# A change to a kernel

A Trainium2 kernel in raw Bass. Each change is traced through the code before it is run; then its result is given, and at the end why.

## The inputs

From the reference program:

~~~python
D_MODEL = 1024
BATCH = 1
SEQ = 512
DEPTH = 2
GRID_W = 64
CTX_LEN = 256
EPS = 1e-6
ROPE_BASE = 10000.0
NEG_INF = -1e30
D_MIX = D_MODEL
GROUP_W = D_MIX // 4
MLA_HEADS = 4
MLA_NOPE = 64
MLA_ROPE = 32
MLA_V = GROUP_W // MLA_HEADS
MLA_Q_RANK = D_MODEL // 4
MLA_KV_RANK = D_MODEL // 8
Q_BLOCK = 128
FN_W = GROUP_W
FN_GROUPS = 4
NA_HEADS = 4
NA_HD = GROUP_W // NA_HEADS
NA_WIN_H = 8
NA_WIN_W = 16
NA_QCOL = 16
NA_KCOL = NA_QCOL + NA_WIN_W
CV_W = GROUP_W
CV_K = 31
D_FF = 4 * D_MODEL
IN_WIDTHS = (MLA_Q_RANK, MLA_KV_RANK, MLA_ROPE, GROUP_W, GROUP_W, GROUP_W, FN_W, 2 * CV_W)
D_IN = MLA_Q_RANK + MLA_KV_RANK + MLA_ROPE + 3 * GROUP_W + FN_W + 2 * CV_W
kernel_name = "hybrid_mla_fnet_natten_conformer_dit"
_drawn_inputs = setup_inputs
def setup_inputs(seed: int = 0) -> dict:
    key = jax.random.key(seed)
    ks = iter(jax.random.split(key, 32))
    def nrm(shape, scale):
        return jax.random.normal(next(ks), shape, jnp.float32) * scale
    def gain(shape):
        return 1.0 + nrm(shape, 0.05)
    L = DEPTH
    return {
        "x": nrm((BATCH, SEQ, D_MODEL), 1.0),
        "c": nrm((BATCH, D_MODEL), 1.0),
        "ctx": nrm((BATCH, CTX_LEN, D_MODEL), 1.0),
        "c_ctx": nrm((D_MODEL,), 1.0),
        "w_mod": nrm((L, D_MODEL, 6 * D_MODEL), 0.5 * D_MODEL ** -0.5),
        "b_mod": nrm((L, 6 * D_MODEL), 0.01),
        "norm1_g": gain((L, D_MODEL)),
        "norm2_g": gain((L, D_MODEL)),
        "w_in": nrm((L, D_MODEL, D_IN), D_MODEL ** -0.5),
        "mla_q_norm": gain((L, MLA_Q_RANK)),
        "mla_w_uq": nrm((L, MLA_Q_RANK, MLA_HEADS * (MLA_NOPE + MLA_ROPE)), MLA_Q_RANK ** -0.5),
        "mla_kv_norm": gain((L, MLA_KV_RANK)),
        "mla_w_ukv": nrm((L, MLA_KV_RANK, MLA_HEADS * (MLA_NOPE + MLA_V)), MLA_KV_RANK ** -0.5),
        "na_rpb": nrm((L, NA_HEADS, 2 * NA_WIN_H - 1, 2 * NA_WIN_W - 1), 0.5),
        "cv_w_dw": nrm((L, CV_K, CV_W), CV_K ** -0.5),
        "cv_b_dw": nrm((L, CV_W), 0.01),
        "cv_ln_g": gain((L, CV_W)),
        "cv_ln_b": nrm((L, CV_W), 0.01),
        "w_out": nrm((L, D_MIX, D_MODEL), D_MIX ** -0.5),
        "w_ff1": nrm((L, D_MODEL, D_FF), D_MODEL ** -0.5),
        "w_ff2": nrm((L, D_FF, D_MODEL), D_FF ** -0.5),
        "final_g": gain((D_MODEL,)),
    }
def setup_inputs(seed=0):
    import zlib
    import numpy as np
    out = dict(_drawn_inputs(seed))
    spreads = {}
    factors = {'ctx': 3.145,
     'b_mod': 2.688,
     'norm1_g': 5.208,
     'mla_q_norm': 8.0,
     'mla_w_uq': 2.798,
     'mla_kv_norm': 8.0,
     'na_rpb': 7.895,
     'cv_b_dw': 8.0,
     'cv_ln_g': 7.353,
     'cv_ln_b': 8.0}
    for name, (base, spread) in spreads.items():
        noise = np.random.default_rng([zlib.crc32(name.encode()), seed]).standard_normal(out[name].shape)
        drawn = base * np.exp(spread * noise) if base else spread * noise
        out[name] = __import__('jax').numpy.asarray(drawn.astype(out[name].dtype))
    for name, factor in factors.items():
        out[name] = (out[name] * factor).astype(out[name].dtype)
    return out
~~~

## The kernel

This version passes the check below. Parts that the changes do not touch are left out, as marked.

~~~python
from contextlib import ExitStack
import concourse.bass as bass
from concourse import mybir
F32 = mybir.dt.float32
F32R = mybir.dt.float32r
ACT = mybir.ActivationFunctionType
ALU = mybir.AluOpType
AX_X = mybir.AxisListType.X
P = 128
D = 1024
KT = D // P
LAT, CTX = 512, 256
T = LAT + CTX
LAYERS = 2
ROWS, COLS = 8, 64
HEADS = 4
HD = 64
FFC = 4
TAPS, HALO = 31, 15
CTX0 = HALO + LAT + HALO
PADW = CTX0 + CTX + 2 * HALO
CONVW = PADW - 2 * HALO
# ... lines 23 to 27 left out
PB, PG1, PG2, PQN, PKVN, PCW, PCB, PLG, PLB = 0, 48, 56, 64, 66, 67, 129, 131, 133
PL = 135
PC = LAYERS * PL
PF = PC + 2 * KT
PE_ = PF + KT
NPAR = PE_ + 1
# ... lines 34 to 39 stand in the diff
    for i in range(16):
        order += [("in", 0, i)] + m0[2 * i:2 * i + 2]
    order += [("out", 0, i) for i in range(8)]
    m1 = [("mod", 1, c, s) for c in range(12) for s in range(4)]
    for j in range(FFC):
        k = 12 * j
# ... lines 46 to 68 left out
def trunk(nc, x, panels, par, w_uq, w_ukv, bias, rope, dft, dft_ch, out):
    ctx = ExitStack()
    with ctx:
        base = (nc.sbuf_base + 31) // 32 * 32
        places = {}
        def at(name, shape, dt, offset):
            places[name] = offset
            return nc.alloc_sbuf_tensor_at(name, shape, dt, offset=base + offset)
        top = [0]
        def new(name, shape, dt=F32, size=None):
            n = 4
            for s in shape[1:]:
                n *= s
            o = top[0]
            top[0] += ((size or n) + 31) // 32 * 32
            return at(name, shape, dt, o)
        ROW = T * 4
        X = new("X", [P, KT, T])
        HHI = new("HHI", [P, KT, T], F32R)
        HLO = new("HLO", [P, KT, T], F32R)
        CHI = new("CHI", [P, KT, T], F32R)
        CLO = new("CLO", [P, KT, T], F32R)
        RAW = new("RAW", [P, RAWS, 1024])
        WLO = at("WLO", [P, RAWS, 1024], F32R, places["RAW"])
        WHI = new("WHI", [P, RAWS, 1024], F32R)
        YPAD = new("YPAD", [P, 2, PADW])
        NAQ = new("NAQ", [P, 2, T])
        NAK = new("NAK", [P, 2, T])
# ... lines 97 to 103 stand in the diff
        PAR = new("PAR", [P, NPAR])
        MODT = new("MODT", [P, LAYERS, 48, 2])
        AC = new("AC", [P, LAYERS, 2, KT, 2])
        CW = new("CW", [P, KT, P], F32R)
        CSILU = new("CSILU", [P, KT, 2])
        MODROW = new("MODROW", [P, 512])
        MT = new("MT", [P, 4, 2])
        NMX = new("NMX", [P, 2, 24])
        SUM = new("SUM", [P, 2, 24])
        RIN = new("RIN", [P, 2, 24])
        assert base + top[0] <= nc.sbuf_usable_end, (base + top[0], nc.sbuf_usable_end)
        h0 = places["HHI"]
        QT = at("QT", [P, HEADS, T], F32, h0)
        KTT = at("KTT", [P, HEADS, T], F32, h0 + 4 * ROW)
        VM = at("VM", [P, 6, 256], F32, h0 + 8 * ROW)
        VN = at("VN", [P, 9, 256], F32, h0 + 10 * ROW)
        PEXP = at("PEXP", [P, 3, T], F32, h0 + 13 * ROW)
        DFT = at("DFT", [P, 2, 1024], F32, h0 + 13 * ROW)
        c0, l0 = places["CHI"], places["CLO"]
        QA = at("QA", [P, 2, T], F32, l0)
        WUQ = at("WUQ", [P, 2, 512], F32, l0 + 2 * ROW)
# ... lines 125 to 131 stand in the diff
        SQQ = at("SQQ", [P, 2, T], F32, c0 + 2 * ROW)
        AB = [at("AB0", [P, 6, 256], F32, c0 + 2 * ROW), at("AB1", [P, 6, 256], F32, l0 + 2 * ROW)]
# ... lines 134 to 140 stand in the diff
        HT = at("HT", [P, 2, T], F32, places["NAK"])
        SQ = at("SQ", [P, 2, T], F32, places["CACC"])
        RELU = at("RELU", [P, 2, T], F32, places["NAQ"])
        SQF = at("SQF", [P, 2, T], F32, places["NAK"])
        PTM = [at("PTM0", [P, 6, LAT], F32, places["NAQ"]), at("PTM1", [P, 6, LAT], F32, places["BM"])]
        CTMP = at("CTMP", [P, T], F32, places["CS"])
        OUTT = at("OUTT", [P, 2, LAT], F32, places["NAK"])
        PS = ctx.enter_context(nc.psum_tensor("PS", [P, 8 * 512], F32))
        G = [PS[:, 0:1024], PS[:, 1024:2048]]
        bank = [PS[:, 512 * b:512 * (b + 1)] for b in range(8)]
        STAT = PS[:, 2048:2048 + T]
        MODACC, MODTP = bank[7], bank[6]
        def sem(name):
# ... lines 154 to 160 stand in the diff
        mod_row, mod_tp, mod_part, mod_done = (
            sem(n) for n in ("mod_row", "mod_tp", "mod_part", "mod_done"))
        ac_ready = sem("ac_ready")
        sq_ready, sq_used, ln_done, rstd_ready, xn_ready, hhi_ready, hlo_ready = (
            sem(n) for n in
            ("sq_ready", "sq_used", "ln_done", "rstd_ready", "xn_ready", "hhi_ready",
             "hlo_ready"))
# ... lines 168 to 177 stand in the diff
        (mean_done, cen_done, csq_done, var_done, cln_done, crstd_done, cn_done) = per_layer(
            "mean_done", "cen_done", "csq_done", "var_done", "cln_done", "crstd_done", "cn_done")
        def per_att(n):
            return [[sem(f"{n}_{a}_l{k}") for a in ("na", "mla")] for k in L2]
        (s_ready, s_bias, nm_ready, exp_done, ri_ready, pn_ready, t_ready, pt_ready, pt_used) = (
            per_att(n) for n in ("s_ready", "s_bias", "nm_ready", "exp_done", "ri_ready", "pn_ready", "t_ready",
                                 "pt_ready", "pt_used"))
        hid_hi, hid_lo = per_layer("hid_hi", "hid_lo")
        out_ready, out_sent = sem("out_ready"), [sem("out_sent0"), sem("out_sent1")]
        def pcol(l, c, n=1):
            return PAR[:, l * PL + c:l * PL + c + n]
# ... lines 189 to 193 left out
        G_IN = [0]
        JOBS = [["kn0", "kn1", "kn2", "kn3", "vm0", "vm1", "q0", "q1", "q2", "q3", "vn0", "vn1", "vn2"]
# ... lines 196 to 200 left out
        G_IN.append(G_FF[0] + 64)
        G_JOB.append(G_IN[1] + 16)
# ... lines 203 to 206 left out
        def units(l, a):
# ... lines 208 to 211 left out
            return [u for h in range(HEADS) for u in
                    [(h, q, False) for q in range(4)] + ([(h, q, True) for q in range(2)] if l == 0 else [])]
        def n_att(l):
            return len(units(l, 0)), len(units(l, 1))
        S_RING, T_RING, P_RING = [3, 2], [2, 1], 3
        def s_at(a, u, n):
            return PS[:, (512, 1024)[a] * (u % S_RING[a]):][:, 0:n]
        def t_at(a, u, n):
# ... lines 220 to 226 stand in the diff
        block = ctx.enter_context(nc.Block())
        @block.sync
        def _(sp):
            def load(i, p, n):
                sp.dma_start(RAW[:, i, :], panels[p, :, :]).then_inc(raw_in[i], 16)
# ... lines 232 to 255 left out
            sp.dma_start(CS[64:P, :], rope).then_inc(rope_in[0], 16)
            sp.dma_start(BM[:], bias[0]).then_inc(bias_in[0], 16)
            stream(RAWS, P_IN[0] + 8 - RAWS)
            for l in L2:
# ... lines 260 to 262 left out
                sp.dma_start(WUQ[:], w_uq[l]).then_inc(wu_in[l], 16)
                sp.dma_start(WUKV[:], w_ukv[l]).then_inc(wu_in[l], 16)
                stream(P_IN[l] + 8, P_FF[l] + 6 - P_IN[l] - 8)
                if l == 0:
                    sp.wait_ge(cat_lo[0], 8)
                    sp.dma_start(BM[:], bias[1]).then_inc(bias_in[1], 16)
                    sp.dma_start(CS[64:P, :], rope).then_inc(rope_in[1], 16)
# ... lines 270 to 276 left out
        def _(act):
# ... lines 278 to 285 left out
            def square(k, kt, w, n):
                act.wait_ge(g_free[n % 2], n // 2 + 1)
# ... lines 288 to 295 left out
            def modulate(k, l, n, w):
                act.wait_ge(ac_ready, 2 * l + n + 1)
                for kt in range(KT):
# ... lines 299 to 301 left out
                    for v, (a, b) in enumerate(spans(w)):
# ... lines 303 to 305 left out
                        last = act.activation(HHI[:, kt, a:b], XN[:, kt % 2, a:b], ACT.Identity, bias=sh, scale=ac)
                    last.then_inc(hhi_ready, 1)
            def cat_tile(l, f, pieces):
                if f:
                    act.wait_ge(cat_lo[l], f)
                c = CAT_ORDER[f]
                for a, b, src, func, kw, perm in pieces:
                    for dst in (CTMP[:, a:b], CHI[:, c, a:b]):
                        if perm:
                            dst = dst.rearrange("p (c r) -> p c r", r=ROWS)
                        last = act.activation(dst, src, func, **kw)
# ... lines 317 to 323 stand in the diff
                    act.wait_ge(nm_ready[l][a], u + 1)
                    if u >= P_RING:
                        act.wait_ge(t_ready[l][a], u - P_RING + 1)
                    act.activation(PEXP[:, u % P_RING, 0:n], s_at(a, u, n), ACT.Exp, bias=NMX[:, a, u:u + 1],
                                   scale=(1.0, MLA_SCALE)[a], accum_out=SUM[:, a, u:u + 1]).then_inc(
                        exp_done[l][a], 1)
                def turned(u):
                    h, q, c = us[u]
                    act.wait_ge(t_ready[l][a], u + 1)
                    if a == 0:
                        n = CTX if c else LAT
                        if u >= P_RING:
                            act.wait_ge(pt_used[l][a], u - P_RING + 1)
                        dst = PTN[:, u % P_RING, 0:n // P, :]
                        src = t_at(a, u, n).rearrange("p (t q) -> p t q", q=P)
                    else:
                        n = CTX if c else T
# ... lines 341 to 346 left out
                def finish(hh):
                    act.wait_ge(pt_used[l][a], (hh + 1) * (len(us) // 2 if a == 0 else 4 if l == 0 else 2))
                    pieces = [(0, LAT, av_at(a, 0), ACT.Copy, {}, False)]
                    if l == 0:
                        pieces.append((LAT, T, av_at(a, 1)[:, 0:CTX], ACT.Copy, {}, False))
                    cat_tile(l, f + hh, pieces)
# ... lines 353 to 359 stand in the diff
                    if 0 <= s - lag < len(us):
# ... lines 361 to 369 stand in the diff
                    for a, b in spans(w):
# ... lines 371 to 387 stand in the diff
                split_hi(p, p)
            act.wait_ge(x_in, 16)
            for c in range(4):
                for s in range(4):
                    p = 4 * c + s
# ... lines 393 to 399 left out
            for l in L2:
# ... lines 401 to 404 left out
                for idx, (kind, i) in enumerate(IN_STEPS[l]):
# ... lines 406 to 411 left out
                    tile, n = TILES[i], G_IN[l] + i
# ... lines 413 to 417 left out
                    free = g_free[n % 2]
                    ct = int(tile[-1]) if tile[-1].isdigit() else 0
                    if tile[0] == "a":
                        act.activation(CACC[:, ct, 0:wt], src, ACT.Copy).then_inc(free, 1)
                    elif tile[0] == "g":
                        if ct:
                            act.wait_ge(glu_done[l], 1)
                        act.activation(SIG[:, 0:wt], src, ACT.Sigmoid).then_inc(free, 1)
                    elif tile == "kv":
# ... lines 427 to 434 left out
                    if tile == "f0":
                        act.wait_ge(kv_stat[l], 1)
                        act.activation(RKV[:], STAT, ACT.Ln, bias=EPSC, scale=1.0 / 128).then_inc(kv_ln[l], 1)
                        act.wait_ge(kv_ln[l], 1)
                        act.activation(RKV[:], RKV[:], ACT.Exp, scale=-0.5).then_inc(kv_rstd[l], 1)
                    if tile == "nq0":
                        act.wait_ge(q_stat[l], 1)
                        rq = SQQ[:, 0, 0:w]
                        act.activation(rq, STAT[:, 0:w], ACT.Ln, bias=EPSC, scale=1.0 / 256).then_inc(q_ln[l], 1)
                        act.wait_ge(q_ln[l], 1)
# ... lines 445 to 448 left out
                for h in range(HEADS):
                    last = act.activation(KTT[64:96, h, :], KRT[64:96, :], ACT.Copy)
                last.then_inc(kt_ready[l], 1)
                for i, job in enumerate(JOBS[l]):
                    n = G_JOB[l] + i
                    if job[:2] == "ab":
                        continue
                    act.wait_ge(job_done, JD[l] + i + 1)
                    j = int(job[-1])
                    free = g_free[n % 2]
                    if job[:2] == "kn":
                        act.activation(KTT[0:64, j, :], G[n % 2][0:64, 0:T], ACT.Copy).then_inc(free, 1)
                    elif job[0] == "q":
                        act.activation(QT[0:64, j, 0:w], G[n % 2][0:64, 0:w], ACT.Copy).then_inc(q_nope[l], 1)
                    else:
# ... lines 464 to 469 stand in the diff
                    act.dma_start(DFT[:, s % 2, :], dft[s]).then_inc(dft_in[l][s % 2], 16)
                for ct in range(2):
                    n = G_DFT[l] + ct
                    act.wait_ge(job_done, JD[l] + len(JOBS[l]) + ct + 1)
# ... lines 474 to 480 stand in the diff
                for m in range(KT):
                    split_hi((P_OUT[l] + m + AHEAD) % RAWS, P_OUT[l] + m + AHEAD)
                    if m:
                        square(k, m - 1, w, G_OUT[l] + m - 1)
                square(k, KT - 1, w, G_OUT[l] + KT - 1)
                rstd(k, w)
                modulate(k, l, 1, w)
                def chunk(l, j, last_chunk):
                    w = T if l == 0 else LAT
                    steps = FF_STEPS[l]
                    for idx, (kind, i) in enumerate(steps):
# ... lines 492 to 501 left out
                        if i < KT:
# ... lines 503 to 505 left out
                            act.activation(RELU[:, i % 2, 0:w], G[n % 2][:, 0:w], ACT.Relu).then_inc(
                                g_free[n % 2], 1)
                            act.wait_ge(g_free[n % 2], j * KT + (n // 2 + 1))
# ... lines 509 to 519 left out
        def _(pe):
            def three(dst, wk, k_slot, hi, lo, kt, w, start, stop):
                wcol = slice(wk * P, (wk + 1) * P)
                for wt, xt, first, last in ((WHI, hi, True, False), (WHI, lo, False, False), (WLO, hi, False, True)):
                    for a, b in spans(w):
                        mm = pe.matmul(dst[:, a:b], wt[:, k_slot, wcol], xt[:, kt, a:b], start=start and first,
                                       stop=stop and last)
# ... lines 527 to 551 left out
            def attention(l, a):
                us = units(l, a)
                per = len(us) // 2
                def scores(u):
# ... lines 556 to 558 left out
                    q0 = (LAT if c else 0) + q * P
                    if a == 0:
                        hp = slice(HD * (h % 2), HD * (h % 2) + HD)
                        lhs = NAQ[hp, h // 2, q0:q0 + P]
                        keys = [(0, LAT, T)] if c else [(0, WINDOW0[q], WINDOW0[q] + 256), (256, LAT, T)]
                        src = [(o, NAK[hp, h // 2, x0:x1]) for o, x0, x1 in keys]
                    else:
                        lhs = QT[0:96, h, q0:q0 + P]
# ... lines 567 to 572 left out
                def turn(u):
                    h, q, c = us[u]
                    n = (CTX if c else (LAT, T)[a]) // P
                    pe.wait_ge(pn_ready[l][a], u + 1)
                    if u >= T_RING[a]:
                        pe.wait_ge(pt_ready[l][a], u - T_RING[a] + 1)
                    tp = t_at(a, u, n * P)
                    for t in range(n):
                        mm = pe.transpose(tp[:, t * P:(t + 1) * P], PEXP[:, u % P_RING, t * P:(t + 1) * P], IDENT[:])
                    mm.then_inc(t_ready[l][a], 1)
                def values(u):
# ... lines 584 to 590 stand in the diff
                        tiles = {0: [0, 1], 1: [6, 7], 2: [7, 8], 3: [2, 3]}[q] + [4, 5]
                    dst = av_at(0, int(c))[HD * (h % 2):HD * (h % 2) + HD, q * P:(q + 1) * P]
                    for t, vt in enumerate(tiles):
                        mm = pe.matmul(dst, VN[:, vt, HD * h:HD * h + HD], PTN[:, u % P_RING, t, :],
                                       start=(t == 0), stop=(t == len(tiles) - 1))
                    mm.then_inc(pt_used[l][0], 1)
                def values_head(u):
# ... lines 598 to 601 left out
                    if h >= 2:
                        pe.wait_ge(cat_hi[l], 7)
                    tiles = [4, 5] if c else range(6)
                    n = CTX if c else LAT
                    src = PTC[:, h % 2, :, :] if c else PTM[h % 2]
                    dst = av_at(1, int(c))[HD * (h % 2):HD * (h % 2) + HD, 0:n]
                    for t, vt in enumerate(tiles):
                        mm = pe.matmul(dst, VM[:, vt, HD * h:HD * h + HD], src[:, t, :], start=(t == 0),
                                       stop=(t == len(tiles) - 1))
                    mm.then_inc(pt_used[l][1], 1)
                la, lb = 2, 3
# ... lines 613 to 628 stand in the diff
                        mm = pe.matmul(STAT[:, a:b], ONES[:], CACC[:, ct, a + s:b + s], start=(ct == 0), stop=(ct == 1))
# ... lines 630 to 641 stand in the diff
                for s in range(4):
                    p = 4 * c + s
                    pe.wait_ge(lo_done, p + 1)
                    if s == 0 and c:
                        pe.wait_ge(mod_row, c)
                    mm = mod_panel(p % RAWS, s)
# ... lines 648 to 651 left out
            for l in L2:
                w = T if l == 0 else LAT
                k = 2 * l
                for idx, (kind, i) in enumerate(IN_STEPS[l]):
# ... lines 656 to 664 left out
                    n = G_IN[l] + i
                    if n >= 2:
                        pe.wait_ge(g_free[n % 2], n // 2)
                    wt = width(l, TILES[i])
# ... lines 669 to 675 left out
                    if TILES[i] == "q1":
                        pe.wait_ge(*in_sq(l, "kv"))
                        for a, b in spans(T):
                            mm = pe.matmul(STAT[:, a:b], ONES[:], RKV[:, a:b], start=True, stop=True)
                        mm.then_inc(kv_stat[l], 1)
                    if TILES[i] == "f1":
                        pe.wait_ge(*in_sq(l, "q1"))
                        pe.wait_ge(kv_ln[l], 1)
                        for ct in range(2):
                            for a, b in spans(w):
                                mm = pe.matmul(STAT[:, a:b], ONES[:], SQQ[:, ct, a:b], start=(ct == 0), stop=(ct == 1))
# ... lines 687 to 692 stand in the diff
                    n = G_JOB[l] + i
                    j = int(job[-1])
                    pe.wait_ge(g_free[n % 2], n // 2)
                    dst = G[n % 2]
                    if job[:2] == "kn":
                        for a, b in spans(T):
                            mm = pe.matmul(dst[0:64, a:b], WUKV[:, 64 * j:64 * j + 64], KVA[:, a:b], start=True, stop=True)
                    elif job[:2] == "vm":
# ... lines 701 to 703 left out
                    elif job[0] == "q":
# ... lines 705 to 710 left out
                    elif job[:2] == "vn":
# ... lines 712 to 716 left out
                                                  IDENT[:])
                    else:
                        if j == 0:
                            pe.wait_ge(const_in, 16)
                        for ct in range(2):
# ... lines 722 to 727 stand in the diff
                for s in range(4):
                    pe.wait_ge(dft_in[l][s % 2], 16 * (s // 2 + 1))
                    for ct in range(2):
                        for cs in range(2):
                            mm = pe.matmul(G[(n + ct) % 2][:, 0:LAT], AB[ct][:, s, cs * P:(cs + 1) * P],
                                           DFT[:, s % 2, cs * 512:(cs + 1) * 512], start=(s == 0 and cs == 0),
                                           stop=(s == 3 and cs == 1))
                        if l == 1 and s == 3:
                            mm.then_inc(job_done, 1)
                    if l == 0 or s < 3:
                        mm.then_inc(dft_used[l], 1)
                if l == 0:
                    pe.wait_ge(dft_in[l][0], 48)
                    for ct in range(2):
                        for s in range(2):
                            for cs in range(2):
                                mm = pe.matmul(G[(n + ct) % 2][:, LAT:T], AB[ct][:, 4 + s, cs * P:(cs + 1) * P],
# ... lines 745 to 753 stand in the diff
                    p, n = P_OUT[l] + m, G_OUT[l] + m
                    pe.wait_ge(lo_done, p + 1)
                    pe.wait_ge(g_free[n % 2], n // 2)
                    for f, kt in enumerate(CAT_ORDER):
                        if m == 0:
# ... lines 759 to 765 left out
                def chunk(l, j, last_chunk):
                    w = T if l == 0 else LAT
                    steps = FF_STEPS[l]
                    for idx, (kind, i) in enumerate(steps):
# ... lines 770 to 779 left out
                        pe.wait_ge(g_free[n % 2], j * 8 + n // 2)
# ... lines 781 to 801 left out
        def _(dve):
# ... lines 803 to 806 left out
            def mod_finish(l, c, cc):
# ... lines 808 to 810 left out
                for v in range(2):
                    last = dve.tensor_tensor(MT[:, :, v], tp[:, :, v], b, ALU.add)
                last.then_inc(mod_part, 1)
                dve.wait_ge(mod_part, c + 1)
                for v in range(2):
                    last = dve.tensor_tensor(MODT[:, l, bass.ds(4 * cc, 4), v], tp[:, :, 2 + v], MT[:, :, v], ALU.add)
                last.then_inc(mod_done, 1)
            def coef(l, n):
                for v in range(2):
                    last = dve.scalar_tensor_tensor(AC[:, l, n, :, v], MODT[:, l, (SC1, SC2)[n]:(SC1, SC2)[n] + KT, v], 1.0,
                                                    pcol(l, (PG1, PG2)[n], KT), ALU.add, ALU.mult)
                last.then_inc(ac_ready, 1)
            def normalize(k, w):
                dve.wait_ge(rstd_ready, k + 1)
                for kt in range(KT + 1):
                    if kt < KT:
                        if kt >= 2:
                            dve.wait_ge(hhi_ready, KT * k + kt - 1)
                        dve.tensor_tensor(XN[:, kt % 2, 0:w], X[:, kt, 0:w], RSTD[:, 0:w], ALU.mult).then_inc(
# ... lines 830 to 835 left out
            def cat_low(l, f):
                w = T if l == 0 else LAT
                c = CAT_ORDER[f]
                dve.wait_ge(cat_hi[l], f + 1)
                dve.tensor_tensor(CLO[:, c, 0:w], CTMP[:, 0:w], CHI[:, c, 0:w].bitcast(F32), ALU.subtract).then_inc(
                    cat_lo[l], 1)
            def residual(l, m, n, gate, w):
                for v, (a, b) in enumerate(spans(w)):
                    last = dve.scalar_tensor_tensor(X[:, m, a:b], G[n % 2][:, a:b], MODT[:, l, gate + m, v:v + 1],
                                                    X[:, m, a:b], ALU.mult, ALU.add)
                last.then_inc(g_free[n % 2], 1)
            def attention(l, a):
                us = units(l, a)
                per = len(us) // 2
                def maxima(u):
                    h, q, c = us[u]
                    n = CTX if c else (LAT, T)[a]
                    dve.wait_ge(s_ready[l][a], u + 1)
                    S = s_at(a, u, n)
                    if a == 0 and not c:
                        dve.tensor_tensor(S[:, 0:256], S[:, 0:256], BM[:, VARIANT[q], h, :], ALU.add).then_inc(
# ... lines 857 to 860 left out
                    else:
                        dve.tensor_reduce(RIN[:, a, u:u + 1], S, AX_X, ALU.max, negate=True).then_inc(s_bias[l][1], 1)
                        dve.wait_ge(s_bias[l][1], u + 1)
                        dve.tensor_scalar(NMX[:, a, u:u + 1], RIN[:, a, u:u + 1], MLA_SCALE, None, ALU.mult).then_inc(
                            nm_ready[l][a], 1)
                def norm(u):
                    h, q, c = us[u]
                    n = CTX if c else (LAT, T)[a]
# ... lines 869 to 872 left out
                    dve.tensor_scalar(pr, pr, RIN[:, a, u:u + 1], None, ALU.mult).then_inc(pn_ready[l][a], 1)
                if a == 0:
                    dve.wait_ge(bias_in[l], 16)
                for s in range(len(us) + 5):
                    if s < len(us):
                        maxima(s)
# ... lines 879 to 887 stand in the diff
                for ct in range(2):
                    for a, b in spans(w):
                        s = 0 if a == 0 else CTX0 - LAT
                        y = CACC[:, ct, a + s:b + s]
                        last = dve.scalar_tensor_tensor(y, STAT[:, a:b], -1.0 / 256, y, ALU.mult, ALU.add)
                    last.then_inc(cen_done[l], 1)
            def conv_low(l):
                w = T if l == 0 else LAT
                dve.wait_ge(crstd_done[l], 1)
                for ct in range(2):
                    for a, b in spans(w):
                        s = 0 if a == 0 else CTX0 - LAT
                        y = CACC[:, ct, a + s:b + s]
                        last = dve.tensor_tensor(y, y, RSTDC[:, a:b], ALU.mult)
# ... lines 902 to 908 stand in the diff
            dve.wait_ge(cw_ready, 2)
            dve.wait_ge(c_ready, 1)
            dve.tensor_copy(CW[:, :, 0:2], CSILU[:]).then_inc(c_ready, 1)
            dve.wait_ge(c_ready, 2)
            dve.tensor_tensor(CW[:, :, 2:4], CSILU[:], CW[:, :, 0:2].bitcast(F32), ALU.subtract).then_inc(cw_ready, 1)
# ... lines 914 to 922 left out
            for l in L2:
# ... lines 924 to 928 left out
                    coef(1, 1)
                normalize(k, T)
                for idx, (kind, i) in enumerate(IN_STEPS[l]):
                    p = P_IN[l] + idx
                    split_lo((p + AHEAD) % RAWS, p + AHEAD)
# ... lines 934 to 939 stand in the diff
                        dve.tensor_tensor(KRT[64:96, :], G[n % 2][64:96, 0:T], CS[64:96, :], ALU.mult)
                        dve.tensor_tensor(ROT[64:96, :], G[n % 2][96:128, 0:T], CS[96:128, :], ALU.mult).then_inc(
                            g_free[n % 2], 1)
                        dve.wait_ge(g_free[n % 2], n // 2 + 1)
                        dve.tensor_tensor(KRT[64:96, :], KRT[64:96, :], ROT[64:96, :], ALU.add).then_inc(kr_ready[l], 1)
                    if l == 0 and i and i % 2 == 0:
                        mod_finish(0, 4 + i // 2 - 1, 4 + i // 2 - 1)
                    if tile == "f0":
                        dve.wait_ge(kv_rstd[l], 1)
                        dve.scalar_tensor_tensor(KVA[:], KVA[:], pcol(l, PKVN), RKV[:], ALU.mult, ALU.mult).then_inc(
                            kvn_ready[l], 1)
                    if tile == "nq0":
                        dve.wait_ge(q_rstd[l], 1)
                        for ct in range(2):
                            last = dve.scalar_tensor_tensor(QA[:, ct, 0:w], QA[:, ct, 0:w], pcol(l, PQN + ct),
                                                            SQQ[:, 0, 0:w], ALU.mult, ALU.mult)
                        last.then_inc(qn_ready[l], 1)
                if l == 0:
# ... lines 958 to 963 stand in the diff
                    if job[0] == "q":
                        dve.wait_ge(q_nope[l], j + 1)
                        if j:
                            dve.wait_ge(q_part[l], 2 * j)
                        dve.tensor_tensor(QT[64:96, j, 0:w], G[n % 2][64:96, 0:w], CS[64:96, 0:w], ALU.mult)
                        dve.tensor_tensor(ROT[64:96, 0:w], G[n % 2][96:128, 0:w], CS[96:128, 0:w], ALU.mult).then_inc(
                            g_free[n % 2], 1)
# ... lines 971 to 984 stand in the diff
                    p, n = P_OUT[l] + m, G_OUT[l] + m
                    split_lo((p + AHEAD) % RAWS, p + AHEAD)
                    dve.wait_ge(w_used, p + 1)
                    residual(l, m, n, GT1, w)
                normalize(k, w)
# ... lines 990 to 1012 left out
            for kt in range(KT):
                if kt >= 2:
                    dve.wait_ge(out_sent[kt % 2], 16 * (kt // 2))
                dve.scalar_tensor_tensor(OUTT[:, kt % 2, :], X[:, kt, 0:LAT], PAR[:, PF + kt:PF + kt + 1], RSTD[:, 0:LAT],
                                         ALU.mult, ALU.mult).then_inc(out_ready, 1)
        @block.gpsimd
        def _(pool):
            pool.memset(IDENT[:], 0.0).then_inc(consts, 1)
            pool.wait_ge(consts, 1)
# ... lines 1022 to 1062 stand in the diff
    from concourse.bass_utils import run_bass_kernel_spmd
    a = {k: np.asarray(v) for k, v in inputs.items()}
    def panel(w):
        kk, m = w.shape
        return w.reshape(kk // P, P, m // P, P).transpose(2, 1, 0, 3).reshape(m // P, P, kk)
    order = np.arange(LAT).reshape(ROWS, COLS).T.reshape(-1)
# ... lines 1069 to 1086 left out
    for p, (name, l, *at) in enumerate(panel_order()):
        part = packed[name, l]
        for i in at:
# ... lines 1090 to 1098 left out
    par += [np.stack([columns(a["c"][0]), columns(a["c_ctx"])], 2).reshape(P, 2 * KT), columns(a["final_g"]),
            np.full((P, 1), EPS, np.float32)]
    par = np.concatenate(par, 1)
    uq = a["mla_w_uq"].reshape(LAYERS, 2, P, HEADS, 96)
    uq = np.concatenate([uq, uq[..., 64 + swap]], -1).transpose(0, 2, 1, 3, 4).reshape(LAYERS, P, 2, 512)
    ukv = a["mla_w_ukv"].reshape(LAYERS, P, HEADS, 2, HD).transpose(0, 1, 3, 2, 4).reshape(LAYERS, P, 512)
    bias = np.empty((LAYERS, P, 3, HEADS, 256), np.float32)
    qc, qr = np.repeat(np.arange(16), ROWS), np.tile(np.arange(ROWS), 16)
    kc, kr = np.repeat(np.arange(32), ROWS), np.tile(np.arange(ROWS), 32)
    for v, block in enumerate((0, 1, 3)):
        col, key = 16 * block + qc[:, None], WINDOW0[block] // ROWS + kc[None, :]
# ... lines 1110 to 1130 left out
    n = np.arange(CTX)
    w = (2 * np.pi * (np.outer(n, n) % CTX) / CTX).reshape(2, P, CTX).transpose(1, 0, 2).reshape(1, P, 512)
# ... lines 1133 to 1143 left out
    back = np.arange(LAT).reshape(COLS, ROWS).T.reshape(-1)
    return y[back].reshape(1, LAT, D)
~~~

## The check

Each version is built for the chip and then run in the instruction-level simulator with its race detector on. The run must end, and the outputs must be finite and agree with the reference within bounds. A version can fail by a data race, a semaphore race, a deadlock, NaN or inf, wrong values, a read of memory that it has not written, or a refusal by the build. The simulator fills memory that was never written with NaN and refuses most reads of bytes that still belong to an earlier tile.

## Change 1, to the kernel above

~~~diff
--- before.py
+++ after.py
@@ -34,6 +34,10 @@
 SH1, SC1, GT1, SH2, SC2, GT2 = (KT * i for i in range(6))
 TILES = ["a0", "g0", "a1", "g1", "kv", "kr", "q0", "q1", "f0", "f1", "nq0", "nq1", "nk0", "nk1", "nv0", "nv1"]
 KEYS = {"kv", "kr", "nk0", "nk1", "nv0", "nv1"}
+CONV_STEP = 5
+CONV_ORDER = [(0, k) for k in range(2 * CONV_STEP)]
+for _k in range(TAPS):
+    CONV_ORDER += [(1, _k)] + ([(0, _k + 2 * CONV_STEP)] if _k + 2 * CONV_STEP < TAPS else [])
 def panel_order():
     order = [("mod", 0, c, s) for c in range(4) for s in range(4)]
     m0 = [("mod", 0, c, s) for c in range(4, 12) for s in range(4)]
@@ -97,7 +101,6 @@
         CACC = new("CACC", [P, 2, CONVW])
         BM = new("BM", [P, 3, HEADS, 256])
         CS = new("CS", [P, T])
-        CTAP = new("CTAP", [P, CONVW])
         CSD = new("CSD", [P, 256])
         IDENT = new("IDENT", [P, P])
         ONES = new("ONES", [P, P])
@@ -125,7 +128,7 @@
         WUKV = at("WUKV", [P, 512], F32, l0 + 2 * ROW + 4096)
         NAVT = at("NAVT", [P, 2, T], F32, l0 + 4 * ROW)
         SIG = at("SIG", [P, T], F32, l0 + 6 * ROW)
-        PTN = at("PTN", [P, 3, 4, P], F32, l0 + 6 * ROW)
+        PTN = at("PTN", [P, 3, 4, P], F32, places["YPAD"])
         RSTDC = at("RSTDC", [P, T], F32, l0 + 6 * ROW)
         KVA = at("KVA", [P, T], F32, c0)
         RKV = at("RKV", [P, T], F32, c0 + ROW)
@@ -134,7 +137,7 @@
         FU = at("FU", [P, 2, T], F32, c0 + 4 * ROW)
         KRT = at("KRT", [P, T], F32, c0 + 6 * ROW)
         ROT = at("ROT", [P, T], F32, c0 + 7 * ROW)
-        SQC = at("SQC", [P, 2, T], F32, c0 + 6 * ROW)
+        SQC = at("SQC", [P, 2, T], F32, l0 + 6 * ROW)
         RSTD = at("RSTD", [P, T], F32, places["YPAD"])
         PTC = at("PTC", [P, 2, 2, CTX], F32, places["YPAD"])
         XN = at("XN", [P, 2, T], F32, places["NAQ"])
@@ -154,7 +157,7 @@
             return ctx.enter_context(nc.semaphore(name))
         raw_in = [sem(f"raw_in{i}") for i in range(RAWS)]
         hi_done, lo_done, w_used = sem("hi_done"), sem("lo_done"), sem("w_used")
-        job_done = sem("job_done")
+        job_done, pads_ready = sem("job_done"), sem("pads_ready")
         g_free = [sem("g_free0"), sem("g_free1")]
         par_in, x_in, const_in, c_ready, cw_ready, consts = (
             sem(n) for n in ("par_in", "x_in", "const_in", "c_ready", "cw_ready", "consts"))
@@ -168,10 +171,10 @@
         L2 = range(LAYERS)
         def per_layer(*names):
             return ([sem(f"{n}_l{k}") for k in L2] for n in names)
-        (bias_in, rope_in, wu_in, in_evac, glu_in, glu_done, conv_step, conv_done, kv_stat, kv_ln, kv_rstd, q_stat, q_ln,
+        (bias_in, rope_in, wu_in, in_evac, glu_done, conv_step, kv_stat, kv_ln, kv_rstd, q_stat, q_ln,
          q_rstd, kvn_ready, qn_ready, kr_part, kr_ready, q_nope, q_part, kt_ready,
          dft_used, cat_hi, cat_lo) = per_layer(
-            "bias_in", "rope_in", "wu_in", "in_evac", "glu_in", "glu_done", "conv_step", "conv_done", "kv_stat", "kv_ln",
+            "bias_in", "rope_in", "wu_in", "in_evac", "glu_done", "conv_step", "kv_stat", "kv_ln",
             "kv_rstd", "q_stat", "q_ln", "q_rstd", "kvn_ready", "qn_ready", "kr_part", "kr_ready", "q_nope",
             "q_part", "kt_ready", "dft_used", "cat_hi", "cat_lo")
         dft_in = [[sem(f"dft_in{s}_l{k}") for s in range(2)] for k in L2]
@@ -220,7 +223,7 @@
             return bank[3 + u % 2][:, 0:n] if a == 0 else PS[:, 2048:2048 + n]
         def av_at(a, c):
             return bank[(5, 6)[a] + c]
-        CAT_ORDER = [4, 5, 2, 3, 6, 7, 0, 1]
+        CAT_ORDER = [6, 7, 4, 5, 2, 3, 0, 1]
         def in_sq(l, tile):
             n = G_IN[l] + TILES.index(tile)
             return g_free[n % 2], n // 2 + 1
@@ -317,7 +320,7 @@
                 last.then_inc(cat_hi[l], 1)
             def attention(l, a):
                 us = units(l, a)
-                f = (2, 6)[a]
+                f = (4, 6)[a]
                 def probs(u):
                     h, q, c = us[u]
                     n = CTX if c else (LAT, T)[a]
@@ -353,7 +356,7 @@
                 lag = 2
                 per = len(us) // 2
                 if a == 0:
-                    act.wait_ge(glu_done[l], 2)
+                    act.wait_ge(conv_step[l], 2 * TAPS)
                 for s in range(len(us) + 5):
                     if s < len(us):
                         probs(s)
@@ -361,9 +364,7 @@
                         turned(s - lag)
                     if s - 4 in (per - 1, 2 * per - 1):
                         finish((s - 4) // per)
-                    if a == 1 and s == 0:
-                        conv_var(l)
-            def conv_var(l):
+            def conv_squares(l):
                 w = T if l == 0 else LAT
                 for ct in range(2):
                     act.wait_ge(cen_done[l], ct + 1)
@@ -371,17 +372,21 @@
                         s = 0 if a == 0 else CTX0 - LAT
                         last = act.activation(SQC[:, ct, a:b], CACC[:, ct, a + s:b + s], ACT.Square)
                     last.then_inc(csq_done[l], 1)
+            def conv_rstd(l):
+                w = T if l == 0 else LAT
                 act.wait_ge(var_done[l], 1)
                 act.activation(RSTDC[:, 0:w], STAT[:, 0:w], ACT.Ln, bias=EPSC, scale=1.0 / 256).then_inc(cln_done[l], 1)
                 act.wait_ge(cln_done[l], 1)
                 act.activation(RSTDC[:, 0:w], RSTDC[:, 0:w], ACT.Exp, scale=-0.5).then_inc(crstd_done[l], 1)
+            def conv_tiles(l):
+                act.wait_ge(q_part[l], 2 * HEADS)
                 for ct in range(2):
                     act.wait_ge(cn_done[l], ct + 1)
                     kw = dict(bias=pcol(l, PLB + ct), scale=pcol(l, PLG + ct))
                     pieces = [(0, LAT, CACC[:, ct, 0:LAT].rearrange("p (r c) -> p c r", r=ROWS), ACT.Silu, kw, True)]
                     if l == 0:
                         pieces.append((LAT, T, CACC[:, ct, CTX0:CTX0 + CTX], ACT.Silu, kw, False))
-                    cat_tile(l, 4 + ct, pieces)
+                    cat_tile(l, ct, pieces)
             act.wait_ge(par_in, 16)
             act.activation(CSILU[:].rearrange("p a b -> p (a b)"), PAR[:, PC:PC + 2 * KT], ACT.Silu).then_inc(c_ready, 1)
             for p in range(AHEAD):
@@ -464,6 +469,11 @@
                         V = VM if job[:2] == "vm" else VN
                         act.activation(V[:, 3 * j:3 * j + 3, :].rearrange("p t d -> p (t d)"), G[n % 2][:, 0:T],
                                        ACT.Copy).then_inc(free, 1)
+                    if job == "kn3":
+                        conv_squares(l)
+                    if job == "q0":
+                        conv_rstd(l)
+                conv_tiles(l)
                 slices = 5 if l == 0 else 4
                 for s in range(2, slices):
                     act.wait_ge(dft_used[l], s - 1)
@@ -474,7 +484,7 @@
                     pieces = [(0, LAT, G[n % 2][:, 0:LAT], ACT.Copy, dict(scale=(LAT * HD) ** -0.5), False)]
                     if l == 0:
                         pieces.append((LAT, T, G[n % 2][:, LAT:T], ACT.Copy, dict(scale=(CTX * HD) ** -0.5), False))
-                    cat_tile(l, ct, pieces)
+                    cat_tile(l, 2 + ct, pieces)
                 attention(l, 0)
                 attention(l, 1)
                 k = 2 * l + 1
@@ -584,7 +594,7 @@
                     h, q, c = us[u]
                     pe.wait_ge(pt_ready[l][0], u + 1)
                     if u >= per:
-                        pe.wait_ge(cat_hi[l], 3)
+                        pe.wait_ge(cat_hi[l], 5)
                     if c:
                         tiles = [4, 5]
                     else:
@@ -613,16 +623,13 @@
                 for s in range(len(us) + lb):
                     if s < len(us):
                         scores(s)
-                    if a == 1 and s == 1:
-                        conv_variance(l)
                     if 0 <= s - la < len(us):
                         turn(s - la)
                     if 0 <= s - lb < len(us):
                         (values, values_head)[a](s - lb)
             def conv_mean(l):
                 w = T if l == 0 else LAT
-                pe.wait_ge(conv_done[l], 2)
-                pe.wait_ge(cat_hi[l], 4)
+                pe.wait_ge(conv_step[l], 2 * TAPS)
                 for ct in range(2):
                     for a, b in spans(w):
                         s = 0 if a == 0 else CTX0 - LAT
@@ -630,12 +637,12 @@
                 mm.then_inc(mean_done[l], 1)
             def conv_variance(l):
                 w = T if l == 0 else LAT
+                pe.wait_ge(cen_done[l], 2)
                 for ct in range(2):
                     pe.wait_ge(csq_done[l], ct + 1)
                     for a, b in spans(w):
                         mm = pe.matmul(STAT[:, a:b], ONES[:], SQC[:, ct, a:b], start=(ct == 0), stop=(ct == 1))
                 mm.then_inc(var_done[l], 1)
-                pe.wait_ge(crstd_done[l], 1)
             pe.wait_ge(consts, 2)
             pe.wait_ge(cw_ready, 3)
             for c in range(4):
@@ -687,6 +694,7 @@
                         mm.then_inc(q_stat[l], 1)
                 if l == 0:
                     mod_turn(11)
+                conv_mean(l)
                 pe.wait_ge(wu_in[l], 32)
                 pe.wait_ge(kvn_ready[l], 1)
                 for i, job in enumerate(JOBS[l]):
@@ -722,6 +730,8 @@
                             mm = pe.matmul(dst[:, 256 * ct:256 * ct + 256], FU[:, ct, P * j:P * j + P], CSD[:], start=True,
                                            stop=True)
                     mm.then_inc(job_done, 1)
+                    if job == "vm1":
+                        conv_variance(l)
                 n = G_DFT[l]
                 pe.wait_ge(g_free[n % 2], n // 2)
                 pe.wait_ge(g_free[(n + 1) % 2], (n + 1) // 2)
@@ -745,9 +755,9 @@
                                                DFT[:, 0, cs * 512 + s * 256:cs * 512 + (s + 1) * 256],
                                                start=(s == 0 and cs == 0), stop=(s == 1 and cs == 1))
                         mm.then_inc(job_done, 1)
-                pe.wait_ge(cat_hi[l], 2)
+                pe.wait_ge(crstd_done[l], 1)
+                pe.wait_ge(cat_hi[l], 4)
                 attention(l, 0)
-                conv_mean(l)
                 attention(l, 1)
                 k = 2 * l + 1
                 for m in range(KT):
@@ -879,9 +889,31 @@
                     if 1 <= s <= len(us):
                         norm(s - 1)
                     if s - 4 in (per - 1, 2 * per - 1):
-                        cat_low(l, (2, 6)[a] + (s - 4) // per)
-                    if a == 1 and s == 0:
-                        conv_low(l)
+                        cat_low(l, (4, 6)[a] + (s - 4) // per)
+            def glu(l, ct):
+                if ct == 0:
+                    dve.wait_ge(pads_ready, l + 1)
+                dve.wait_ge(*in_sq(l, f"a{ct}"))
+                dve.wait_ge(*in_sq(l, f"g{ct}"))
+                y = YPAD[:, ct, HALO:HALO + LAT].rearrange("p (r c) -> p c r", r=ROWS)
+                last = dve.tensor_tensor(y, CACC[:, ct, 0:LAT].rearrange("p (c r) -> p c r", r=ROWS),
+                                         SIG[:, 0:LAT].rearrange("p (c r) -> p c r", r=ROWS), ALU.mult)
+                if l == 0:
+                    last = dve.tensor_tensor(YPAD[:, ct, CTX0 + HALO:CTX0 + HALO + CTX], CACC[:, ct, LAT:T],
+                                             SIG[:, LAT:T], ALU.mult)
+                last.then_inc(glu_done[l], 1)
+            def conv_tap(l, at):
+                ct, tap = CONV_ORDER[at]
+                wide = CONVW if l == 0 else LAT
+                acc, y = CACC[:, ct, 0:wide], YPAD[:, ct, tap:tap + wide]
+                if tap == 0:
+                    dve.wait_ge(glu_done[l], ct + 1)
+                    dve.tensor_scalar(acc, y, pcol(l, PCW + ct), pcol(l, PCB + ct), ALU.mult, ALU.add).then_inc(
+                        conv_step[l], 1)
+                else:
+                    dve.wait_ge(conv_step[l], CONV_ORDER.index((ct, tap - 1)) + 1)
+                    dve.scalar_tensor_tensor(acc, y, pcol(l, PCW + 2 * tap + ct), acc, ALU.mult, ALU.add).then_inc(
+                        conv_step[l], 1)
             def conv_center(l):
                 w = T if l == 0 else LAT
                 dve.wait_ge(mean_done[l], 1)
@@ -902,7 +934,7 @@
                     last.then_inc(cn_done[l], 1)
                 dve.wait_ge(cn_done[l], 2)
                 for ct in range(2):
-                    cat_low(l, 4 + ct)
+                    cat_low(l, ct)
             dve.memset(CW[:].bitcast(F32), 0.0).then_inc(cw_ready, 1)
             dve.memset(ONES[:], 1.0)
             dve.memset(MODROW[:], 0.0).then_inc(cw_ready, 1)
@@ -934,6 +966,11 @@
                     if kind == "m":
                         continue
                     tile, n = TILES[i], G_IN[l] + i
+                    if tile in ("a1", "kv"):
+                        glu(l, 0 if tile == "a1" else 1)
+                    if i >= 2:
+                        for c in range(CONV_STEP * (i - 2), min(CONV_STEP * (i - 1), 2 * TAPS)):
+                            conv_tap(l, c)
                     if tile == "kr":
                         dve.wait_ge(rope_in[l], 16)
                         dve.wait_ge(w_used, p + 1)
@@ -958,6 +995,7 @@
                     mod_finish(0, 11, 11)
                     dve.wait_ge(mod_done, 12)
                     coef(0, 1)
+                conv_center(l)
                 for i, job in enumerate(JOBS[l]):
                     n = G_JOB[l] + i
                     j = int(job[-1])
@@ -971,14 +1009,15 @@
                         dve.wait_ge(g_free[n % 2], n // 2 + 1)
                         dve.tensor_tensor(QT[64:96, j, 0:w], QT[64:96, j, 0:w], ROT[64:96, 0:w], ALU.add).then_inc(
                             q_part[l], 2)
+                        if j == HEADS - 1:
+                            conv_low(l)
                     elif job[:2] == "ab":
                         dve.wait_ge(job_done, JD[l] + i + 1)
                         dve.tensor_copy(AB[0][:, j, :], G[n % 2][:, 0:256])
                         dve.tensor_copy(AB[1][:, j, :], G[n % 2][:, 256:512]).then_inc(g_free[n % 2], 1)
                 for ct in range(2):
-                    cat_low(l, ct)
+                    cat_low(l, 2 + ct)
                 attention(l, 0)
-                conv_center(l)
                 attention(l, 1)
                 k = 2 * l + 1
                 for m in range(KT):
@@ -1022,41 +1061,8 @@
             pool.affine_select(out=IDENT[:], in_=IDENT[:], compare_op=ALU.not_equal, fill=1.0, base=0,
                                pattern=[[-1, P]], channel_multiplier=1).then_inc(consts, 1)
             for l in L2:
-                full = l == 0
-                wide = CONVW if full else LAT
                 pool.wait_ge(hlo_ready, KT * (2 * l) + KT)
-                step = 1
-                pool.memset(YPAD[:], 0.0).then_inc(conv_step[l], 1)
-                pool.wait_ge(conv_step[l], 1)
-                for ct in range(2):
-                    n = G_IN[l] + TILES.index(f"g{ct}")
-                    pool.wait_ge(g_free[(n - 1) % 2], (n - 1) // 2 + 1)
-                    pool.wait_ge(g_free[n % 2], n // 2 + 1)
-                    y = YPAD[:, ct, HALO:HALO + LAT].rearrange("p (r c) -> p c r", r=ROWS)
-                    last = pool.tensor_tensor(y, CACC[:, ct, 0:LAT].rearrange("p (c r) -> p c r", r=ROWS),
-                                              SIG[:, 0:LAT].rearrange("p (c r) -> p c r", r=ROWS), ALU.mult)
-                    if full:
-                        last = pool.tensor_tensor(YPAD[:, ct, CTX0 + HALO:CTX0 + HALO + CTX], CACC[:, ct, LAT:T],
-                                                  SIG[:, LAT:T], ALU.mult)
-                    last.then_inc(glu_done[l], 1)
-                for ct in range(2):
-                    pool.wait_ge(glu_done[l], ct + 1)
-                    if ct:
-                        pool.wait_ge(conv_done[l], ct)
-                    pool.tensor_scalar(CACC[:, ct, 0:wide], YPAD[:, ct, 0:wide], pcol(l, PCW + ct), pcol(l, PCB + ct),
-                                       ALU.mult, ALU.add)
-                    for tap in range(1, TAPS):
-                        pool.tensor_scalar(CTAP[:, 0:wide], YPAD[:, ct, tap:tap + wide], pcol(l, PCW + 2 * tap + ct), None,
-                                           ALU.mult).then_inc(conv_step[l], 1)
-                        step += 1
-                        pool.wait_ge(conv_step[l], step)
-                        last = pool.tensor_tensor(CACC[:, ct, 0:wide], CACC[:, ct, 0:wide], CTAP[:, 0:wide], ALU.add)
-                        if tap == TAPS - 1:
-                            last.then_inc(conv_done[l], 1)
-                        else:
-                            last.then_inc(conv_step[l], 1)
-                            step += 1
-                            pool.wait_ge(conv_step[l], step)
+                pool.memset(YPAD[:], 0.0).then_inc(pads_ready, 1)
 def kernel(**inputs):
     import numpy as np
     import concourse.bacc as bacc
~~~

### Trace

1. Hunks in order.
- CONV_STEP=5 and CONV_ORDER are added.
- CTAP goes. PTN moves to YPAD. SQC moves to CLO rows 6-7.
- pads_ready is added; glu_in and conv_done go.
- CAT_ORDER becomes [6,7,4,5,2,3,0,1]; attention's f becomes (4,6).
- ACT: attention(0) waits on conv_step 62. conv_var splits into conv_squares (after kn3), conv_rstd (after q0) and conv_tiles (after the jobs). The DFT tiles become f=2,3.
- PE: values waits cat_hi 5. conv_mean comes before the jobs, conv_variance after vm1. The waits before attention become crstd_done 1 and cat_hi 4.
- DVE: glu, conv_tap, conv_center before the jobs, conv_low after q3.
- Pool's per-layer loop keeps only the `hlo_ready` wait and the YPAD memset.

2. CONV_ORDER. The first ten entries are (0,0)..(0,9). Then each k gives (1,k) and, while k+10<31, (0,k+10): 31+21 entries. The total is 62 = 2*TAPS. Taps run at i=2..15, five each, as range(5(i-2), min(5(i-1),62)): i=2 gives 0-4, i=14 gives 60-61, i=15 gives range(65,62), which is empty. All 62 are issued.

3. Tap waits. (0,1) waits for index 0 +1 = 1. (1,0) has index 10 and waits glu_done 2. (1,1) has index 12 and waits 11. (0,11) has index 13 and waits index((0,10))+1 = 12. conv_step is incremented by DVE only. Can an increment by a later instruction meet the wait for an earlier one? VectorE is strict FIFO, as the Trainium skill's TensorE page says, and a tap waits on a value reached only when all increments through its predecessor have fired, provided completion is in order. In the ring, before (1,1) issues, (0,10) may be in flight, with count 11 or 12; the wait of 11 is met by (1,0), the earlier of the two. In-order completion on one engine makes it right.

4. conv_tap at i=2 (tile a1), entries 0-4. Order in the body: glu(l,0) at a1, then the taps. glu ct=0 waits pads_ready l+1 and the a0 and g0 evacuations. It writes YPAD, then increments glu_done. Tap 0 waits glu_done 1 and overwrites CACC[:,0], which glu read earlier, in order and completed. With l==0 glu has two tensor_tensor instructions and the increment rides on the last, so FIFO completion covers the first.

5. glu ct=1 runs at "kv", i=4, and waits a1 (i=2) and g1 (i=3). These are already issued by PE, and ACT evacuates them without needing DVE beyond glu_done 1 for g1, supplied at i=2. For (1,0), index 10 is at i=4 (10-14), after glu(l,1). That fits.

6. In-loop deadlock question: at tile i, DVE has issued split_lo for panel p+AHEAD first, so taps delay it but do not stop it. glu(0) at i=2 waits in_sq g0, whose matmul is at i=1. PE there needs lo_done for that panel, already issued by DVE, since AHEAD panels lead. No cycle appears.

7. SIG sits at l0+6*ROW and HLO is separate. SIG's second write waits glu_done 1. CACC[:,1] is written by ACT at a1; in layer 1, its earlier readers include the RELU/SQ users. SQ lies over CACC, SQF and HT over NAK. These uses precede the input tiles, ordered as before.

8. YPAD aliases RSTD, PTC and PTN. RSTD is read by DVE in normalize. The Pool memset waits hlo_ready KT*2l+KT. hlo_ready is incremented in left-out lines; in normalize(k) with k=2l the last count is 8(2l+1), and DVE's XN multiplies that read RSTD precede it. PTC of layer 0, read by PE in attention(1), comes before the residual and normalize chain. PTN likewise. What is new: DVE writes the YPAD interior after pads_ready, so Pool's write is ordered.

9. PTN over YPAD: ACT's turned writes it after conv_step 62, so every tap read has completed. PTC is written in attention 1 by ACT. PTN spans 3*4*128*4 = 6144 bytes and YPAD spans 2*PADW*4. CTX0=542, PADW=828, giving 6624 bytes. PTC is 2*2*256*4 = 4096. It overlaps PTN slots 0-1, which PE reads in values of attention 0. Does ACT's PTC write wait for that? ACT's finish of attention 0 waits pt_used[l][0] for the full len(us) (hh=1: 2*len/2), before attention 1. This closes it. The old PTN over SIG region also overlapped RSTDC; now it is free of it.

10. SQC moves to l0+6*ROW, two rows, the end of CLO (8 rows). It overlaps SIG and RSTDC row 6. ACT conv_squares writes after cen_done 1; cen_done follows mean_done, which follows conv_step 62, after both glu reads of SIG. RSTDC is written by ACT in conv_rstd after var_done, when PE's reads of SQC[:,0] are done. cat_low writes CLO[:,c] for c=6 first: f=0 writes CLO row 6, which is RSTDC itself. When? cat_low(l,0) is the last part of conv_low, after `dve.wait_ge(cn_done[l], 2)`, so all RSTDC reads precede. Row 7 holds SQC[:,1], already read by var_done. Both close.

11. CHI side. cat_tile f=0 writes CHI[:,6], which is KRT (c0+6*ROW); f=1 writes CHI[:,7], ROT. KRT is read by ACT itself into KTT[64:96] before the jobs. ROT is read by DVE at q3's final add, and ACT waits `q_part[l], 2 * HEADS` before conv_tiles. Each q adds q_part 2, so 8 after q3. Closed by that line.

12. f=2,3 write CHI and CLO rows 4,5. CHI 4-5 is FU, read by PE in the ab jobs; the DFT results come after job_done for the DFT, after those jobs. CLO 4-5 is NAVT, read in the vn jobs, also before. f=4,5 write rows 2,3. CHI 2-3 is AB0 (c0+2*ROW, 6144 bytes = 2 rows) and SQQ; CLO 2-3 is AB1, whose size is 6*256*4 = 6144 = 2 rows, and WUQ/WUKV (6144). AB is read by the DFT matmuls, ended by job_done. f=6,7 write rows 0,1: KVA and QA, consumed in jobs, and RKV, consumed before them. With DFT in f=2,3 after the DFT reads, all is ordered.

13. Where is QA read? In the q jobs, which precede. But conv_low's cat_low(f=0,1) runs inside the job loop after q3 on DVE and waits cat_hi 1, which ACT makes in conv_tiles, after the job loop on ACT. ACT's loop must first evacuate the jobs after q3: vn0, vn1, vn2. PE issues vn0 after g_free waits. The l=0 list is printed as kn0-3, vm0, vm1, q0-3, vn0-2, then left-out entries, presumably ab. ACT skips the ab jobs with `continue`. Does any vn evacuation need DVE? vn needs g_free from q3 (DVE, incremented before conv_low) and from vn itself by ACT. From ab2 on, PE's ab jobs wait for g_free from earlier ab, which DVE frees after conv_low. ACT's conv_tiles needs cn_done (DVE, before cat_low), q_part 8 and, for f=1, cat_lo 1, which DVE's cat_low(l,0) gives after cat_hi 1. No cycle.

14. CTMP is over CS. conv_tiles writes CTMP; q3's CS reads complete before q_part 8. cat_tile f=0 needs no cat_lo. The rope reload waits cat_lo 8. Closed.

15. STAT is PS[2048:2816], banks 4 and 5. conv_mean after mod_turn(11): STAT's last readers before it are ACT's kv Ln and q Ln. PE writes STAT in conv_mean after conv_step 62. Does anything order it behind ACT's read in q_ln? DVE itself waits `q_rstd[l], 1` at nq0 (i=10), which follows q_ln, and only later issues taps 60-61 at i=14. So 62 implies the read is over. The mod row and turn use banks 7 and 6, clear of STAT.

16. conv_center reads STAT after mean_done. PE's next STAT write is conv_variance, after `pe.wait_ge(cen_done[l], 2)`. ACT's conv_rstd reads it, and PE waits crstd_done 1 before attention. The job banks 0-3 stay disjoint from STAT. In ACT order, kn3 then squares then vm0, vm1, q0 then rstd: conv_squares needs only DVE and the mean, and PE's conv_variance sits after vm1, before q0. No cycle arises there.

17. Removed PE waits between the attentions: cat_hi 4 and conv_done; crstd_done also leaves attention 1. First trip of attention 1: scores(0) writes banks 0-1 and scores(1) banks 2-3. The last values(u) of attention 0 waited pt_ready for the last unit, which follows its exp and ACT's read of banks 3-4. So banks 0-4 are free. turn(0) writes banks 4-5, and bank 5 is av_at(0,0), read by ACT's finish(1). turn(0) waits pn_ready, then exp_done, and ACT's queue places that Exp after finish(1). Values for MLA in banks 6-7 wait pt_ready, later still. Ordered without the removed wait.

18. The other counts. Before attention 0, cat_hi 4 means conv 2 plus DFT 2, so ACT's reads of G are over. `cat_hi[l], 5` for u>=per is finish(0), f=4. MLA's 7 is unchanged. The channel map is kept: conv 6,7, DFT 4,5, neighbourhood 2,3, MLA 0,1.

19. Legality and values. DVE tensor_scalar and scalar_tensor_tensor take fp32 SBUF operands with [P,1] pointer scalars, all from partition 0. Tap 0 adds the bias and taps 1-30 accumulate in the same order as before. The memset leaves the halos zero. The layer 1 JOBS list is left out; nothing printed shows kn3, vm1 or q0 missing.

20. No fault was found. The riskiest access is PE's turn(0) of attention 1 into bank 5 with the old wait gone, closed by `pe.wait_ge(pn_ready[l][a], u + 1)` through ACT's queue order. Next is conv_tiles over ROT, closed by `act.wait_ge(q_part[l], 2 * HEADS)`. The forecast is a pass.

Verdict before the run: it passes the check (chance of passing: 83 in 100).

### Result

The version passed the check.

## Why change 1 passed

A near version failed with a data race:

~~~text
PsumBankConflict: PSUM bank conflict (core 0): PE WRITE(PS) and the earlier DVE READ(PS) both use PSUM bank 4, partitions 0-31, and nothing orders them: the earlier instruction is DVE instruction #215 and engine PE is only synchronized with DVE instructions through #214.
Prior Instruction I-9045 : DVE TensorScalarPtr out=[dt.float32@CACC_60_set+798:[[1596, 128], [1, 512]]] in=[dt.float32@PS_set+2048:[[4096, 128], [1, 512]], -0.00390625, dt.float32@CACC_60_set+798:[[1596, 128], [1, 512]]] op0=AluOpType.mult reverse0=False op1=AluOpType.add reverse1=False apply_transpose=False is_tensor_scalar_addr=False is_scalar_tensor_tensor=True is_tensor_tensor_scan=False negate_second_output=False 
[cut]
~~~

From that version to this one:

~~~diff
--- before.py
+++ after.py
@@ -638,4 +638,5 @@
             def conv_variance(l):
                 w = T if l == 0 else LAT
+                pe.wait_ge(cen_done[l], 2)
                 for ct in range(2):
                     pe.wait_ge(csq_done[l], ct + 1)
~~~

`conv_variance` is the easiest place to break. It restarts STAT (`start=(ct == 0)`) in banks 4 and 5, which `conv_center` on DVE reads once for each `ct`. ACT squares `ct` 0 after `cen_done` 1, so `csq_done` 1 says nothing of DVE's second pass. The near version had only that wait.

Its message fits: the DVE read is at `PS_set+2048` and its CACC operand is at +798. CONVW is 828 - 30 = 798, so this is the first span of `ct` 1. PE was synchronized only through #214, likely the last instruction of `ct` 0. The PE instruction is cut off; it is likely the first variance matmul.

`pe.wait_ge(cen_done[l], 2)` makes PE wait for both passes. The deciding rule, from the PSUM page and the message, is that two engines may not use one bank and quadrant unordered. Here the write would also destroy means that DVE still needs. The other end is held by `mean_done` before DVE reads and by `var_done` before ACT does.

The trace in hindsight. The forecast was right. Step 16 decided it: it names `pe.wait_ge(cen_done[l], 2)` between `conv_center`'s reads and PE's next STAT write. It does not show that `csq_done` 1 alone would be too weak, and step 20 ranks two other accesses as riskier.

Step 7 is false in "its earlier readers include the RELU/SQ users": SQ is placed over CACC, but RELU is over NAQ.

Steps 6, 8 and 15 rest partly on left-out lines (AHEAD, the `hlo_ready` and `q_rstd` increments), and step 13 guesses with "presumably ab". The pass settles those orders for the simulator only; the chip is not run.

To carry over. When a statistic's matmul is moved to reuse the PSUM banks of an earlier one, check that it waits for the last read of the old result, and not only for a signal derived from the first of several passes.
